# Opening phase reordered under a manual VectorE and ScalarE schedule with PE warm-up matmuls; square sums of the output projection deferred by one step

A Trainium2 kernel in Tile, reviewed for correctness before it was run.

## The reference

~~~python
import jax, jax.numpy as jnp
from jax import lax
import numpy as np
D_MODEL = 1024
BATCH = 1
SEQ = 1024
DEPTH = 1
DEC_BATCH = 8
DEC_SEQ = 4
PAST_LEN = 2048
PAGE_SIZE = 128
A_WIDTH = D_MODEL // 4
CONV_W = 3
HEAD_DIM = 64
N_Q = (D_MODEL // 2) // HEAD_DIM
N_KV = 2
Q_PER_KV = N_Q // N_KV
B_WIDTH = N_Q * HEAD_DIM
KV_WIDTH = N_KV * HEAD_DIM
WINDOW = 128
CHUNK = 128
C_GROUPS = 4
C_WIDTH = D_MODEL // 4
C_GDIM = C_WIDTH // C_GROUPS
N_BRANCH = 3
D_FF = 2816
FFN_CONV_W = 3
EPS = 1e-6
NEG = -1e30
SPLITS = (A_WIDTH, A_WIDTH, A_WIDTH, B_WIDTH, KV_WIDTH, KV_WIDTH, C_WIDTH, C_WIDTH, N_BRANCH * D_MODEL)
PROJ_WIDTH = sum(SPLITS)
SPLIT_IDX = tuple(int(s) for s in np.cumsum(SPLITS)[:-1])
kernel_name = 'hybrid_gated_conv_swa_chunkmlp_step'
def rmsnorm(x, g):
    xf = x.astype(jnp.float32)
    y = xf * lax.rsqrt(jnp.mean(xf * xf, axis=-1, keepdims=True) + EPS)
    return (y * g.astype(jnp.float32)).astype(x.dtype)
def causal_dwconv(z, prev, w, b=None):
    width = w.shape[0]
    t = z.shape[1]
    full = jnp.concatenate([prev.astype(z.dtype), z], axis=1)
    y = sum(w[i] * full[:, i:i + t] for i in range(width))
    if b is not None:
        y = y + b
    return y, full[:, full.shape[1] - (width - 1):]
def sink_softmax(s, sinks):
    sk = sinks.astype(jnp.float32)[..., None, None]
    m = jnp.maximum(jnp.max(s, axis=-1, keepdims=True), sk)
    p = jnp.exp(s - m)
    return p / (jnp.sum(p, axis=-1, keepdims=True) + jnp.exp(sk - m))
def window_attn_prompt(q, k, v, sinks):
    bsz, s_len = q.shape[0], q.shape[1]
    nb = s_len // WINDOW
    qb = q.reshape(bsz, nb, WINDOW, N_KV, Q_PER_KV, HEAD_DIM)
    kb = k.reshape(bsz, nb, WINDOW, N_KV, HEAD_DIM)
    vb = v.reshape(bsz, nb, WINDOW, N_KV, HEAD_DIM)
    kk = jnp.concatenate([jnp.concatenate([jnp.zeros_like(kb[:, :1]), kb[:, :-1]], axis=1), kb], axis=2)
    vv = jnp.concatenate([jnp.concatenate([jnp.zeros_like(vb[:, :1]), vb[:, :-1]], axis=1), vb], axis=2)
    s = jnp.einsum('bnqhgd,bnkhd->bnhgqk', qb, kk, preferred_element_type=jnp.float32) * (HEAD_DIM ** -0.5)
    i = jnp.arange(WINDOW)[:, None]
    j = jnp.arange(2 * WINDOW)[None, :]
    diff = i + WINDOW - j
    band = (diff >= 0) & (diff < WINDOW)
    has_prev = jnp.arange(nb)[:, None, None] > 0
    mask = band[None] & (has_prev | (j >= WINDOW)[None])
    p = sink_softmax(jnp.where(mask[None, :, None, None], s, NEG), sinks)
    o = jnp.einsum('bnhgqk,bnkhd->bnqhgd', p.astype(vv.dtype), vv)
    rows = min(WINDOW, s_len)
    return o.reshape(bsz, s_len, B_WIDTH), k[:, s_len - rows:], v[:, s_len - rows:]
def window_attn_sample(q, k, v, ck, cv, sinks):
    bsz, t = q.shape[0], q.shape[1]
    r = ck.shape[1]
    kk = jnp.concatenate([ck.astype(k.dtype), k], axis=1)
    vv = jnp.concatenate([cv.astype(v.dtype), v], axis=1)
    qg = q.reshape(bsz, t, N_KV, Q_PER_KV, HEAD_DIM)
    s = jnp.einsum('bqhgd,bkhd->bhgqk', qg, kk, preferred_element_type=jnp.float32) * (HEAD_DIM ** -0.5)
    diff = jnp.arange(t)[:, None] + r - jnp.arange(r + t)[None, :]
    mask = (diff >= 0) & (diff < WINDOW)
    p = sink_softmax(jnp.where(mask, s, NEG), sinks)
    o = jnp.einsum('bhgqk,bkhd->bqhgd', p.astype(vv.dtype), vv)
    return o.reshape(bsz, t, B_WIDTH), kk[:, t:], vv[:, t:]
def chunk_spatial_gate(u, v, w_s, b_s):
    L = v.shape[2]
    tri = jnp.tril(jnp.ones((L, L), dtype=bool))
    w = jnp.where(tri, w_s[:, :L, :L], jnp.zeros((), w_s.dtype))
    mixed = jnp.einsum('gts,bnsgc->bntgc', w, v) + b_s[:, :L].T[None, None, :, :, None]
    return u * mixed
def hybrid_layer(x, conv_a_prev, win_k, win_v, ffn_prev,
                 w_in, conv_a_w, sinks, w_s, b_s, g_v, w_ba, w_bb, w_bc, w_o,
                 g_pre, g_post, g_pre_f, g_post_f, w_up, conv_f_w, conv_f_b, w_down):
    bsz, t, _ = x.shape
    h = rmsnorm(x, g_pre)
    p = h @ w_in
    a_in, a_b, a_c, q, k, v, c_u, c_v, gates = jnp.split(p, SPLIT_IDX, axis=-1)
    za, conv_a_new = causal_dwconv(a_c * a_in, conv_a_prev, conv_a_w)
    ya = a_b * za
    q = q.reshape(bsz, t, N_Q, HEAD_DIM)
    k = k.reshape(bsz, t, N_KV, HEAD_DIM)
    v = v.reshape(bsz, t, N_KV, HEAD_DIM)
    if win_k is None:
        yb, k_new, v_new = window_attn_prompt(q, k, v, sinks)
    else:
        yb, k_new, v_new = window_attn_sample(q, k, v, win_k, win_v, sinks)
    L = min(t, CHUNK)
    n = t // L
    vn = rmsnorm(c_v, g_v)
    yc = chunk_spatial_gate(c_u.reshape(bsz, n, L, C_GROUPS, C_GDIM),
                            vn.reshape(bsz, n, L, C_GROUPS, C_GDIM), w_s, b_s).reshape(bsz, t, C_WIDTH)
    g = jax.nn.sigmoid(gates.astype(jnp.float32)).astype(x.dtype).reshape(bsz, t, N_BRANCH, D_MODEL)
    merged = g[:, :, 0] * (ya @ w_ba) + g[:, :, 1] * (yb @ w_bb) + g[:, :, 2] * (yc @ w_bc)
    x = x + rmsnorm(merged @ w_o, g_post)
    up = rmsnorm(x, g_pre_f) @ w_up
    upc, ffn_new = causal_dwconv(up, ffn_prev, conv_f_w, conv_f_b)
    fa, fb = jnp.split(upc, 2, axis=-1)
    x = x + rmsnorm((jax.nn.silu(fa) * fb) @ w_down, g_post_f)
    return x, conv_a_new, k_new, v_new, ffn_new, vn
def setup_inputs(seed: int = 0) -> dict:
    key = jax.random.key(seed)
    ks = iter(jax.random.split(key, 32))
    f32 = jnp.float32
    nrm = lambda shape, scale: jax.random.normal(next(ks), shape, f32) * scale
    win_rows = min(WINDOW, PAST_LEN)
    return {
        'x_prompt': nrm((BATCH, SEQ, D_MODEL), 1.0),
        'x_sample': nrm((DEC_BATCH, DEC_SEQ, D_MODEL), 1.0),
        'state_conv_a': nrm((DEPTH, DEC_BATCH, CONV_W - 1, A_WIDTH), 1.0),
        'cache_win_k': nrm((DEPTH, DEC_BATCH, win_rows, N_KV, HEAD_DIM), 1.0),
        'cache_win_v': nrm((DEPTH, DEC_BATCH, win_rows, N_KV, HEAD_DIM), 1.0),
        'state_ffn_conv': nrm((DEPTH, DEC_BATCH, FFN_CONV_W - 1, 2 * D_FF), 1.0),
        'w_in': nrm((DEPTH, D_MODEL, PROJ_WIDTH), D_MODEL ** -0.5),
        'conv_a_w': nrm((DEPTH, CONV_W, A_WIDTH), CONV_W ** -0.5),
        'attn_sinks': nrm((DEPTH, N_KV, Q_PER_KV), 1.0),
        'spatial_w': nrm((DEPTH, C_GROUPS, CHUNK, CHUNK), CHUNK ** -0.5),
        'spatial_b': 1.0 + nrm((DEPTH, C_GROUPS, CHUNK), 0.1),
        'g_v': 1.0 + nrm((DEPTH, C_WIDTH), 0.05),
        'w_branch_a': nrm((DEPTH, A_WIDTH, D_MODEL), A_WIDTH ** -0.5),
        'w_branch_b': nrm((DEPTH, B_WIDTH, D_MODEL), B_WIDTH ** -0.5),
        'w_branch_c': nrm((DEPTH, C_WIDTH, D_MODEL), C_WIDTH ** -0.5),
        'w_out': nrm((DEPTH, D_MODEL, D_MODEL), D_MODEL ** -0.5),
        'g_pre_mix': 1.0 + nrm((DEPTH, D_MODEL), 0.05),
        'g_post_mix': 1.0 + nrm((DEPTH, D_MODEL), 0.05),
        'g_pre_ffn': 1.0 + nrm((DEPTH, D_MODEL), 0.05),
        'g_post_ffn': 1.0 + nrm((DEPTH, D_MODEL), 0.05),
        'w_up': nrm((DEPTH, D_MODEL, 2 * D_FF), D_MODEL ** -0.5),
        'conv_ffn_w': nrm((DEPTH, FFN_CONV_W, 2 * D_FF), FFN_CONV_W ** -0.5),
        'conv_ffn_b': nrm((DEPTH, 2 * D_FF), 0.01),
        'w_down': nrm((DEPTH, D_FF, D_MODEL), D_FF ** -0.5),
    }
def reference(x_prompt, x_sample, state_conv_a, cache_win_k, cache_win_v, state_ffn_conv,
              w_in, conv_a_w, attn_sinks, spatial_w, spatial_b, g_v, w_branch_a, w_branch_b,
              w_branch_c, w_out, g_pre_mix, g_post_mix, g_pre_ffn, g_post_ffn, w_up,
              conv_ffn_w, conv_ffn_b, w_down):
    yp, ys = x_prompt, x_sample
    bp = x_prompt.shape[0]
    ca_p, wk_p, wv_p, ff_p = [], [], [], []
    ca_s, wk_s, wv_s, ff_s, cv_s = [], [], [], [], []
    for l in range(DEPTH):
        wts = (w_in[l], conv_a_w[l], attn_sinks[l], spatial_w[l], spatial_b[l], g_v[l],
               w_branch_a[l], w_branch_b[l], w_branch_c[l], w_out[l], g_pre_mix[l], g_post_mix[l],
               g_pre_ffn[l], g_post_ffn[l], w_up[l], conv_ffn_w[l], conv_ffn_b[l], w_down[l])
        zeros_a = jnp.zeros((bp, CONV_W - 1, A_WIDTH), yp.dtype)
        zeros_f = jnp.zeros((bp, FFN_CONV_W - 1, 2 * D_FF), yp.dtype)
        yp, ca, k_new, v_new, ff, _ = hybrid_layer(yp, zeros_a, None, None, zeros_f, *wts)
        ca_p.append(ca); wk_p.append(k_new); wv_p.append(v_new); ff_p.append(ff)
        ys, ca, k_new, v_new, ff, vn = hybrid_layer(ys, state_conv_a[l], cache_win_k[l], cache_win_v[l],
                                                    state_ffn_conv[l], *wts)
        ca_s.append(ca); wk_s.append(k_new); wv_s.append(v_new); ff_s.append(ff); cv_s.append(vn)
    return (yp, ys,
            jnp.stack(ca_p), jnp.stack(wk_p), jnp.stack(wv_p), jnp.stack(ff_p),
            jnp.stack(ca_s), jnp.stack(wk_s), jnp.stack(wv_s), jnp.stack(ff_s), jnp.stack(cv_s))
_drawn_inputs = setup_inputs
def setup_inputs(seed=0):
    import zlib
    import numpy as np
    out = dict(_drawn_inputs(seed))
    spreads = {}
    factors = {'attn_sinks': 7.746, 'conv_ffn_b': 7.18}
    for name, (base, spread) in spreads.items():
        noise = np.random.default_rng([zlib.crc32(name.encode()), seed]).standard_normal(out[name].shape)
        drawn = base * np.exp(spread * noise) if base else spread * noise
        out[name] = __import__('jax').numpy.asarray(drawn.astype(out[name].dtype))
    for name, factor in factors.items():
        out[name] = (out[name] * factor).astype(out[name].dtype)
    return out
~~~

## The kernel before

This version passed the check below.

Parts that the change does not touch are left out, as marked.

~~~python
from contextlib import ExitStack
import numpy as np
import concourse.bass as bass
import concourse.tile as tile
from concourse import bacc, mybir
from concourse.bass_utils import run_bass_kernel_spmd
from concourse.masks import make_identity
F32 = mybir.dt.float32
F32R = mybir.dt.float32r
AF = mybir.ActivationFunctionType
ALU = mybir.AluOpType
AX = mybir.AxisListType
PSUM = bass.MemoryType.PSUM
DRAM = bass.MemoryType.DRAM
P = 128
D = 1024
SEQ = 1024
NS = 32
T = SEQ + NS
CW = 352
CHUNKS = (0, 1, 2)
NKD = 8
NFF = 22
HALO = 2 + SEQ + 8 * 6
CONV = HALO - 2
EPS = 1e-6
NEG = -1e30
SCALE = 0.125
LAST = 16
DOWN = [(0, 4), (4, 8), (8, 12), (12, 16)]
PLAIN = 3
NC1 = 8 * 4 + 6 + 32 + 8 + 2
NCST = NC1 + 132 + 44
NCA = 768
def body(tc, i, o):
# ... lines 36 to 38 left out
    with top, tc.manual_schedule(engines={mybir.EngineType.PE}):
        open_pool = lambda st, name, **kw: st.enter_context(tc.tile_pool(name=name, **kw))
# ... lines 41 to 45 left out
        cst = fixed.tile([P, NCST], F32, name="cst")
        ident = fixed.tile([P, P], F32, name="ident")
        ones = fixed.tile([P, 1], F32, name="ones")
        nhalf = fixed.tile([P, 4], F32, name="nhalf")
        nsink = fixed.tile([P, 10], F32, name="nsink")
        R = fixed.tile([P, T], F32, name="R")
        Y = fixed.tile([P, 16, T], F32R, name="Y")
        M = fixed.tile([P, 8 * T], F32, name="M")
        M8 = M.rearrange("p (k t) -> p k t", k=8)
        Yf = Y.rearrange("p s t -> p (s t)")
        x2d = dram.tile([P, 8, T], F32, name="x2d")
        y2d = dram.tile([P, NFF, T], F32, name="y2d")
# ... lines 58 to 80 left out
        def sub(out, a, b, eng=dve):
            eng.tensor_tensor(out, a, b, op=ALU.subtract)
        def mm(out, lhsT, rhs, start, stop, more=False):
            pe.matmul(out, lhsT, rhs, start=start, stop=stop, skip_group_check=more)
        def sample(ap):
# ... lines 86 to 90 left out
        def bank():
# ... lines 92 to 94 left out
            return b[0].tile([P, 512], F32, name=b[1], tag=b[1]) if type(b) is tuple else b
        def aux():
            return psX.tile([P, 512], F32, name="aux", tag="aux")
        loads, raws, items, made, room = [], [], [], [], {}
        xraw, limit = [None], [1 << 30]
        def load(ahead):
            while len(raws) < min(ahead, len(loads)):
# ... lines 102 to 106 left out
                elif pair:
                    raw = xraw[0].tile([P, 4, P], F32, name="xraw", tag="xraw")
                else:
                    raw = stage.tile([P, 4, P], F32, name="raw", tag="raw")
                nc.sync.dma_start(raw[:, :n, :], src)
                raws.append(raw)
        def split(raw, n, where, eng):
            if where is None:
                wh = stage.tile([P, 4, P], F32R, name="wh", tag="wh")
                wl = stage.tile([P, 4, P], F32R, name="wl", tag="wl")
# ... lines 117 to 120 left out
            return wh, wl
        def make(ahead):
            while len(made) < min(ahead, limit[0], len(items)):
                need, _, fn = items[len(made)]
# ... lines 125 to 128 left out
        def add(src, nk, eng, where=None):
            for k0 in range(0, nk, 4):
                n = min(4, nk - k0)
                at = len(loads)
                loads.append((src[:, k0 : k0 + n, :], n, False))
                def fn(at=at, n=n, k0=k0):
                    raw, raws[at] = raws[at], None
                    to = where() if callable(where) else where
                    return split(raw, n, to and [t[:, k0 : k0 + n, :] for t in to], eng)
                items.append((at, n, fn))
        def add_pair(one, two):
            at = len(loads)
            for src in (one, two):
                for k0 in (0, 4):
                    loads.append((src[:, k0 : k0 + 4, :], 4, True))
            tmp = []
            def part(q):
                def fn():
                    if q == 2:
                        tmp.append(xraw[0].tile([P, 4, P], F32, name="xraw", tag="xraw"))
# ... lines 149 to 152 left out
                        tt(raws[at + 1], raws[at + 1], a11, ALU.subtract)
                    raw = tmp.pop() if q == 3 else raws[at + (0, 1, 0, None, 2, 3, 1)[q]]
                    return split(raw, 4, None, dve)
                return fn
            for q in range(7):
                items.append((at + min(3, q), 4, part(q)))
        taken = [0]
        def products(nk, hi, lo, evac, chunks=CHUNKS, cols=cc, pieces=None):
            ps = {}
            for pi, k0 in enumerate(range(0, nk, 4)):
                n = min(4, nk - k0)
                if pieces is None:
                    make(taken[0] + 3)
                    wh, wl = made[taken[0]]
                    assert items[taken[0]][1] == n
                    taken[0] += 1
                else:
                    make(pieces + pi + (1 if pieces < 6 else 3))
                    wh, wl = made[pieces + pi]
                for c in chunks:
                    cs = cols(c)
# ... lines 174 to 176 left out
                    for k in range(n):
                        first = k0 + k == 0
                        end = k0 + k == nk - 1
                        mm(t, wh[:, k, :], hi(k0 + k)[:, cs], first, False)
                        mm(t, wh[:, k, :], lo(k0 + k)[:, cs], False, False)
                        mm(t, wl[:, k, :], hi(k0 + k)[:, cs], False, end)
                    if k0 + n == nk:
                        evac(c, t)
                    yield
        HC = 264
        def halves(p):
            one, two = ((0, 1), (3, 2))[p]
            return slice(one * HC, (one + 1) * HC), slice(two * HC, (two + 1) * HC)
        def strassen(B, new, evac, parts=(0, 1)):
            acc = {}
            for q, (bank_, name) in enumerate(zip("XWXVXXV", ("11", "21", "T2", "T1", "T3", "T4", "22"))):
                make(taken[0] + 3)
                wh, wl = made[taken[0]]
                taken[0] += 1
                for p in parts:
                    first = q in (0, 1, 3)
                    if first:
                        acc[p, bank_] = new(bank_)
                    t = acc[p, bank_][:, :HC]
                    for k in range(4):
                        h, l = B(name, k, p)
                        mm(t, wh[:, k, :], h, first and k == 0, False, not first)
                        mm(t, wh[:, k, :], l, False, False, not first)
                        mm(t, wl[:, k, :], h, False, k == 3, not first)
                    evac(q, p, t)
                    yield
        home = [0, 1]
        def combo(n, h, p):
            return Yf[:, ((home[p] * 4 + n) * 2 + h) * 4 * HC :][:, : 4 * HC].rearrange("p (k t) -> p k t", k=4)
        def combos(X, p):
            one, two = halves(p)
            b11, b12, b21, b22 = X[:, 0:4, one], X[:, 0:4, two], X[:, 4:8, one], X[:, 4:8, two]
            def part(n, z):
                copy(combo(n, 0, p), z)
                sub(combo(n, 1, p), z, f32(combo(n, 0, p)))
            tt(b11, b12, b11, ALU.subtract)
            tt(b12, b22, b12, ALU.subtract)
            yield
            tt(b22, b22, b11, ALU.subtract)
            part(1, b22)
            yield
            part(0, b11)
            part(2, b12)
            yield
            tt(b21, b21, b22, ALU.subtract)
            part(3, b21)
        def drain(*units):
            for g in units:
                for _ in g:
                    pass
        def unit(*args, **kw):
            for _ in products(*args, **kw):
                pass
        def rstd_of(acc, out):
            parts = acc if type(acc) is list else [acc]
            if len(parts[0].shape) > 2:
                tt(acc[:, 0, :], acc[:, 0, :], acc[:, 1, :], ALU.add)
                parts = [acc[:, 0, :]]
            w = parts[0].shape[-1]
            nb = next(n for n in range(-(-w // P), w) if w % n == 0)
            bs = w // nb
            st = aux()[:bs, :nb]
            for j in range(nb):
                for q, part in enumerate(parts):
                    mm(st[:, j : j + 1], part[:, j * bs : (j + 1) * bs], ones, q == 0, q == len(parts) - 1)
            return factor_of([st], w, out)
        hold = [False]
        def factor_of(sums, w, out):
            bs = sums[0].shape[0]
            nb = w // bs
            v = fixed.tile([P, 4], F32, name="rs", bufs=4)[:bs, :nb]
            for j, st in enumerate(sums):
                dve.tensor_scalar(v[:, j : j + st.shape[1]], st, 1.0 / D, EPS, ALU.mult, ALU.add)
            pool.tensor_tensor(v, v, nhalf[:bs, :nb], op=ALU.pow)
            if hold[0]:
                u = fixed.tile([P, 4], F32, name="ru", bufs=2)[:bs, :nb]
                dve.tensor_copy(u, v)
                v = u
            def spread():
                bc = aux()[:, :w]
                for j in range(nb):
                    pe.transpose(bc[:, j * bs : (j + 1) * bs], v[:, j : j + 1].to_broadcast([bs, P]), ident[:bs, :bs])
                copy(out, bc)
                return bc
            return spread
        hp = open_pool(top, "hp", bufs=1)
        H = hp.tile([P, 16, T], F32R, name="H")
        Hhi, Hlo = (lambda k: H[:, k, :]), (lambda k: H[:, 8 + k, :])
        win = lambda u: i["win"][u]
        sigd = dram.tile([P, 24, T], F32, name="sigd")
        nc.scalar.dma_start(cst[:, :NC1], i["cst"][:, :NC1])
        dve.memset(nhalf, -0.5)
        dve.memset(ones, 1.0)
        warm = fixed.tile([P, 4], F32, name="warm")
        copy(warm, nhalf)
        make_identity(nc, ident)
        for u in range(3):
            add(win(16 + u), 8, dve, [Y[:, 8 + 2 * u + h, 0:1024].rearrange("p (k m) -> p k m", k=8) for h in range(2)])
        add(win(19), 8, dve)
        for u in range(20, 40, 2):
# ... lines 282 to 284 left out
        for u in range(3, 16):
            add(win(u), 8, pool)
        for n in range(8):
            add(i["wa"][n], 2, dve)
            add(i["wc"][n], 2, dve)
            add(i["wb"][n], 4, dve)
        whole = lambda t: [t[h][..., 0:1024].rearrange("p (k m) -> p k m", k=8) for h in range(2)]
        wow = len(items)
        w0 = []
        add(i["wo"][0], 8, dve, lambda: whole(w0[0]))
        for n in range(1, 8):
            add(i["wo"][n], 8, dve, whole([Y[:, 2 * n + h, :] for h in range(2)]))
        limit[0] = wow + 2
        upw = len(items)
        for j in range(2):
            for part in range(2):
                add(i["wu"][j + NFF * part], 8, dve, whole([Y[:, 4 * j + 2 * part + h, :] for h in range(2)]))
        for j in range(2, NFF):
            if PLAIN <= j < NFF - 1:
                add_pair(i["wu"][j], i["wu"][j + NFF])
                continue
            for part in range(2):
                add(i["wu"][j + NFF * part], 8, dve)
        for g0, g1 in DOWN:
            for n in range(8):
                add(i["wd"][n, :, g0:g1, :], g1 - g0, dve)
        lastw = len(items)
        Hf = H.rearrange("p s t -> p (s t)")
        nl = (NFF - LAST) * P
        rest_of = [Yf[:, 12 * T + nl * q :][:, :nl] for q in range(5)] + [Hf[:, nl * q :][:, :nl] for q in range(11)]
        for n in range(8):
            add(i["wd"][n, :, LAST:NFF, :], NFF - LAST, dve,
                [rest_of[2 * n + h].rearrange("p (k m) -> p k m", m=P) for h in range(2)])
        room[3] = R[:, 544:T]
        def load_x(c, k, n=2):
            nc.sync.dma_start(M8[:, k : k + n, cc(c)], i["x"][c, :, k : k + n, :])
        load(1)
        load_x(0, 0, 1)
        load_x(0, 1, 1)
        for k in (2, 4, 6):
            load_x(0, k)
        load(4)
        for c in (1, 2):
            for k in range(0, 8, 2):
                load_x(c, k)
        with ExitStack() as gs:
            psW = open_pool(gs, "psW", bufs=2, space=PSUM)
            wide = [psW]
            banks[:] = [(psA, "mm")] * 3 + [(psW, "wb")] * 2
            sg = open_pool(gs, "sg", bufs=1)
            def evac_gate(u):
                def f(c, ps):
                    s = sg.tile([P, CW], F32, name="g", bufs=3)
                    act.activation(s, ps, AF.Sigmoid)
                    nc.scalar.dma_start(sigd[:, u - 16, cc(c)], s)
                return f
            def first(c, steps):
                for u in range(3):
                    unit(8, Hhi, Hlo, evac_gate(16 + u), (c,), pieces=2 * u)
                    steps[u]()
            def normed(c):
                for k0, n in ((0, 1), (1, 1), (2, 2), (4, 2), (6, 2)) if c == 0 else ((0, 2), (2, 2), (4, 2), (6, 2)):
                    x = M8[:, k0 : k0 + n, cc(c)]
                    for k in range(k0, k0 + n):
                        m = M8[:, k, cc(c)]
                        dve.scalar_tensor_tensor(m, m, g_pre[:, k : k + 1], R[:, cc(c)], ALU.mult, ALU.mult)
                    h, l = H[:, k0 : k0 + n, cc(c)], H[:, 8 + k0 : 8 + k0 + n, cc(c)]
                    copy(h, x)
                    sub(l, x, f32(h))
            later = {}
            def end(c):
                later[c]()
                normed(c)
            nothing = lambda: None
            with tc.tile_pool(name="su", bufs=1) as su:
                def start(c):
                    acc = su.tile([P, 2, CW], F32, name="acc", bufs=2)
                    for k in range(0, 8, 2):
                        sq = su.tile([P, 2, CW], F32, name="sq", bufs=2) if k else acc
                        act.activation(sq, M8[:, k : k + 2, cc(c)], AF.Square)
                        if k:
                            tt(acc, acc, sq, ALU.add)
                    later[c] = rstd_of([acc[:, 0, :], acc[:, 1, :]], R[:, cc(c)])
                make(2)
                start(0)
                end(0)
                start(1)
                make(4)
                first(0, [lambda: end(1), lambda: start(2), lambda: end(2)])
            sx = open_pool(gs, "sx", bufs=7, reuse_waits="tile")
            xraw[0] = sx
            first(1, [nothing] * 3)
            drain(combos(M8, 0))
            first(2, [nothing] * 3)
            taken[0] = 6
            unit(8, Hhi, Hlo, evac_gate(19))
            drain(combos(M8, 1))
            banks[3:] = []
            ring = [M[:, 528 * r : 528 * (r + 1)] for r in range(16)]
            used = [0]
            new = lambda b: {"X": psA, "V": psX, "W": wide[0]}[b].tile(
                [P, 512], F32, name={"X": "mm", "V": "aux", "W": "wb"}[b], tag={"X": "mm", "V": "aux", "W": "wb"}[b])
            def evac_pair(u):
                g = {}
                def f(q, p, t):
                    if q == 0:
                        for n in range(2):
# ... lines 392 to 394 left out
                    c11, c12, c21, c22 = (g[n, p][:, h] for n in range(2) for h in (one, two))
                    store = lambda n: nc.scalar.dma_start(sigd[:, u + n - 16, 528 * p : 528 * (p + 1)], g[n, p])
                    if q == 0:
                        copy(c11, t)
# ... lines 399 to 407 left out
                    if q == 5:
                        act.activation(c21, t, AF.Sigmoid)
                        act.activation(c22, c22, AF.Sigmoid)
                        store(1)
                    if q == 6:
                        tt(c12, t, c12, ALU.add)
                        act.activation(g[0, p], g[0, p], AF.Sigmoid)
                        store(0)
                return f
# ... lines 417 to 422 left out
            for u in range(20, 40, 2):
                for _ in strassen(B, new, evac_pair(u)):
                    pass
        vT = M[:, 0:T]
        cvT = M[:, T : 3 * T].rearrange("p (j t) -> p j t", j=2)
        A = [M[:, 3168 + HALO * j : 3168 + HALO * (j + 1)] for j in range(2)]
        Z = M[:, 5316 : 5316 + HALO]
        S = [M[:, 6390 + 1024 * s : 6390 + 1024 * (s + 1)] for s in range(2)]
        with tc.tile_pool(name="pa", bufs=1) as pa, tc.tile_pool(name="psS", bufs=1, space=PSUM) as psS:
            ca = pa.tile([P, NCA], F32, name="ca")
# ... lines 433 to 435 left out
            wth = pa.tile([P, 4, P], F32R, name="wth")
            wtl = pa.tile([P, 4, P], F32R, name="wtl")
            wss = pa.tile([NS, 4, NS], F32, name="wss")
            ks = pa.tile([P, NS], F32, name="ks")
            qs = pa.tile([P, 4, NS], F32, name="qs")
            vs = pa.tile([NS, P], F32, name="vs")
            vns = pa.tile([NS, 256], F32, name="vns")
            cax = pa.tile([P, 2, 18], F32, name="cax")
            ptx = pa.tile([P, 2, 512], F32R, name="ptx")
            pts = [Y[:, 8, 0:1024].rearrange("p (h t) -> p h t", h=2),
                   Y[:, 9, 0:1024].rearrange("p (h t) -> p h t", h=2), ptx]
            def evac_v(c, ps):
                copy(vT[:, cc(c)], ps)
                if c == 2:
                    nc.sync.dma_start(o["vx"], vT[:, 896:T])
            def evac_cv(j):
                def f(c, ps):
                    copy(cvT[:, j, cc(c)], ps)
                return f
            def evac_k(c, ps):
# ... lines 456 to 463 left out
                if c == 2:
                    copy(ks, kf[:, 320:352])
                    nc.sync.dma_start(o["kx"], cvT[:, 1, 896:T])
            def evac_q(j):
                def f(c, ps):
# ... lines 469 to 533 left out
            def vnorm(src, rows, out, gain):
                ss = pa.tile([P, 1], F32, name="ssv", bufs=2)[:rows]
                rs = pa.tile([P, 1], F32, name="rsv", bufs=2)[:rows]
# ... lines 537 to 540 left out
            def mix(n):
# ... lines 542 to 547 left out
                vnh = pa.tile([P, 2, P], F32R, name="vnh")
                vnl = pa.tile([P, 2, P], F32R, name="vnl")
# ... lines 550 to 582 left out
            def attend(n, jp):
# ... lines 584 to 586 left out
                sp = psS.tile([P, 4, 256], F32, name="sp")
# ... lines 588 to 590 left out
                ng, l, es, mx = (pa.tile([P, 4], F32, name=nm, bufs=2) for nm in ("ng", "l", "es", "mx"))
# ... lines 592 to 639 left out
            def attend_sample():
# ... lines 641 to 646 left out
                for g in range(2):
# ... lines 648 to 656 left out
                    ng, l, es, mx = (pa.tile([P, 1], F32, name=nm, bufs=2) for nm in ("ngs", "ls", "ess", "mxs"))
# ... lines 658 to 667 left out
                    for p in range(3):
# ... lines 669 to 677 left out
                        for b in range(nb):
                            c0 = (4 * p + b) * P + 64 * g
                            v = vc[:, c0 : c0 + 64] if p < 2 else vs[:, 64 * g : 64 * g + 64]
                            mm(yo, v, ph[:rows, b * P : (b + 1) * P], p == 0 and b == 0, p == 2)
                    y = room[h, 1024:1152].rearrange("p (j t) -> p j t", j=4)
                    copy(y, yo.rearrange("p (j t) -> p j t", j=4))
                    copy(Y[h, 0:4, blk], y)
                    sub(Y[h, 4:8, blk], y, f32(Y[h, 0:4, blk]))
            wraw = S[0][:, 0:512].rearrange("p (g t) -> p g t", g=4)
            nc.sync.dma_start(wss, i["wss"])
            nc.sync.dma_start(wraw, i["wst"])
            nc.sync.dma_start(ca, i["ca"])
            nc.sync.dma_start(cst[:, NC1:], i["cst"][:, NC1:])
            dve.tensor_scalar_mul(nsink, sinks, -1.0)
            pool.affine_select(wraw, wraw, pattern=[[0, 4], [1, P]],
                               compare_op=ALU.is_ge, fill=0.0, base=0, channel_multiplier=-1)
            copy(wth, wraw)
            sub(wtl, wraw, f32(wth))
            pool.affine_select(wss, wss, pattern=[[0, 4], [1, NS]],
                               compare_op=ALU.is_ge, fill=0.0, base=0, channel_multiplier=-1)
            def flow(*evacs):
                for ev in evacs:
                    if ev in halos:
                        halo_a(halos[ev])
                    yield from products(8, Hhi, Hlo, ev)
            halos = {}
            for _ in flow(evac_v, evac_cv(0), evac_k, evac_q(0), evac_q(1)):
                pass
            ac = [evac_ac(j) for j in range(2)]
            halos = {ac[j]: j for j in range(2)}
            w = flow(evac_q(2), evac_q(3), evac_cv(1), evac_ain(0), ac[0], evac_ain(1), ac[1])
            drawn = 0
            def draw(n):
                nonlocal drawn
                while drawn < n:
                    next(w, None)
                    drawn += 1
            draw(1)
            live, mixed = {}, {}
            for a in range(18):
                goal = lambda q: min(42, 1 + -(-(3 * a + q) * 82 // 105))
                if a < 16:
                    n, jp = a % 8, a // 8
                    live[a] = attend(n, jp)
                    next(live[a])
                    if not jp:
                        values(n)
                    else:
                        mixed[a] = mix(n)
                        next(mixed[a])
                draw(goal(1))
                if a > 1:
                    next(live[a - 2], None)
                draw(goal(2))
                if a and a < 17:
                    next(live[a - 1])
                draw(goal(3))
                if a - 1 in mixed:
                    next(mixed[a - 1], None)
            draw(43)
            ws = attend_sample()
            next(ws)
            ms = mix_sample()
            next(ms)
            slots = {3: 1, 12: 1, 13: 1, 14: 1, 15: 1, 16: 1, 19: 1, 20: 1, 21: 2, 22: 4}
            for t, _ in enumerate(flow(evac_cu(0), evac_cu(1), evac_ab(0), evac_ab(1))):
                if t == 2:
                    next(ms, None)
                for _ in range(slots.get(t, 0)):
                    next(ws, None)
            for _ in ws:
                pass
        psB = open_pool(top, "psB", bufs=2, space=PSUM)
        banks[:] = [(psA, "mm")] * 3 + [(psB, "wb")] * 2
        wide[0], xraw[0] = psB, None
        pw = ExitStack()
        w0.append(open_pool(pw, "pw", bufs=1).tile([P, 2, 1024], F32R, name="w0").rearrange("p h m -> h p m"))
        with tc.tile_pool(name="pb", bufs=1) as pb:
            sig = {}
            def load_g(n):
                for b in (0, 2, 1):
                    for c in CHUNKS:
                        s = sig[b, n, c] = pb.tile([P, CW], F32, name="sig", tag="sig", bufs=12)
                        nc.sync.dma_start(s, sigd[:, 8 * b + n, cc(c)])
            def evac_y(b, n):
                def f(c, ps):
                    m, s = M8[:, n, cc(c)], sig.pop((b, n, c))
                    if b == 0:
                        tt(m, ps, s, ALU.mult)
                        return
                    tt(s, ps, s, ALU.mult)
                    last = tt(m, m, s, ALU.add, pool)
                    if n == 1 and b == 1 and c == 2:
                        with tc.issue_after(last.ins):
                            nc.scalar.dma_start(o["wk"], i["ck"][:, 4:, :])
                            nc.scalar.dma_start(o["wv"], i["cv"][:, 4:, :])
                    if b == 1:
                        copy(H[:, n, cc(c)], m)
                        sub(H[:, 8 + n, cc(c)], m, f32(H[:, n, cc(c)]))
                return f
            for n in range(8):
                load_g(n)
                unit(2, lambda k: Y[:, 12 + k, :], lambda k: Y[:, 14 + k, :], evac_y(0, n))
                unit(2, lambda k: Y[:, 8 + k, :], lambda k: Y[:, 10 + k, :], evac_y(2, n))
                unit(4, lambda k: Y[:, k, :], lambda k: Y[:, 4 + k, :], evac_y(1, n))
        pcs = ExitStack()
        pc = open_pool(pcs, "pc", bufs=1)
        sums = {}
        def evac_o(n, acc):
            def f(c, ps):
                act.activation(M8[:, n, cc(c)], ps, AF.Identity, scale=g_post[:, n : n + 1])
                if c == 2:
                    if n == 0:
                        act.activation(acc, ps, AF.Square)
                        return
                    sq = pc.tile([P, CW], F32, name="sq", bufs=1)
                    act.activation(sq, ps, AF.Square)
                    tt(acc, acc, sq, ALU.add)
                elif n < 2:
                    act.activation(acc[:, n, :], ps, AF.Square)
                else:
                    if n % 2 == 0:
                        sums[c] = pc.tile([P, 2, CW], F32, name="sq2", bufs=1)
                    act.activation(sums[c][:, n % 2, :], ps, AF.Square)
                    if n % 2:
                        tt(acc, acc, sums[c], ALU.add)
            return f
        def load_xr(c, n, xr, queue=nc.sync):
            queue.dma_start(xr, i["x"][c, :, n : n + 2, :])
        def chain(c, acc, rs, xr, acc2, sq, fill):
            def wait(n):
                return [None] * n
            queue = nc.sync if c < 2 else nc.scalar
            yield
            spread = rstd_of(acc, rs)
            next(fill, None)
            yield from wait(2)
            spread()
            for n in range(0, 8, 2):
                m = M8[:, n : n + 2, cc(c)]
                tt(m, m, rs.unsqueeze(1).to_broadcast([P, 2, CW]), ALU.mult)
                tt(m, m, xr[n // 2], ALU.add)
                queue.dma_start(x2d[:, n : n + 2, cc(c)], m)
                if c == 2 and n < 4:
                    load_xr(c, n + 4, xr[n // 2], queue)
                for q in range(2):
                    if n == 0:
                        act.activation(acc2[:, q, :], m[:, q, :], AF.Square)
                    else:
                        act.activation(sq[q], m[:, q, :], AF.Square)
                if n:
                    for q in range(2):
                        tt(acc2[:, q, :], acc2[:, q, :], sq[q], ALU.add)
                yield
            yield from wait(3)
            spread = rstd_of([acc2[:, 0, :], acc2[:, 1, :]], R[:, cc(c)])
            next(fill, None)
            yield from wait(2)
            spread()
            def scale(n):
                for k in range(n, n + 2):
                    x = M8[:, k, cc(c)]
                    dve.scalar_tensor_tensor(x, x, g_pre_f[:, k : k + 1], R[:, cc(c)], ALU.mult, ALU.mult)
            scale(0)
            for n in range(0, 8, 2):
                h, l, m = H[:, n : n + 2, cc(c)], H[:, 8 + n : 10 + n, cc(c)], M8[:, n : n + 2, cc(c)]
                copy(h, m)
                if n < 6:
                    scale(n + 2)
                sub(l, m, f32(h))
                if n == 2:
                    yield
        limit[0] = upw + 2
        steps = []
        order = ExitStack()
        order.enter_context(tc.manual_schedule(engines={mybir.EngineType.DVE}))
        hold[0] = True
        for c in CHUNKS:
            if c < 2:
                xr = [pc.tile([P, 2, CW], F32, name="xr", bufs=4) for _ in range(4)]
                for n in range(0, 8, 2):
                    load_xr(c, n, xr[n // 2])
            acc = pc.tile([P, 2, CW], F32, name="acc") if c < 2 else R[:, cc(2)]
            for n in range(8):
                for _ in products(8, Hhi, Hlo, evac_o(n, acc), (c,), pieces=wow + 2 * n):
                    for step in steps:
                        next(step, None)
                if c == 2 and n < 4:
                    limit[0] = upw + 2 * n + 2 if n < 3 else 1 << 30
                    make(min(limit[0], upw + 8))
            if c < 2:
                pair = lambda name, **kw: pc.tile([P, 2, CW], F32, name=name, **kw)
                sq = pair("sq3")
                steps.append(chain(c, acc, pc.tile([P, CW], F32, name="rs"), xr, pair("acc2"),
                                   [sq[:, 0, :], sq[:, 1, :]], iter(())))
        pcs.close()
        pw.close()
        taken[0] = upw + 8
        home[:] = [1, 0]
        us = ExitStack()
        with us:
            up = open_pool(us, "up", bufs=1)
            sff = up.tile([P, 44, 8, 2], F32, name="sff")
            nc.scalar.dma_start(sff, i["sff"])
            U = [up.tile([P, HALO], F32, name=f"U{j}") for j in range(4)]
            for u in U:
                pool.memset(u[:, 0:2], 0.0)
            fx = R[:, 0:792].rearrange("p (f i) -> p f i", i=18)
            def cz():
                return up.tile([P, CONV], F32, name="cz", bufs=3)
            def tile_of(j, part):
                return j + NFF * part, U[(2 * j + part) % 4]
            def old(f, u):
                pool.tensor_copy(sample(u[:, 1026:HALO])[:, :, 0:2], sff[:, f])
            def evac_u(u):
                def f(c, ps):
                    if c < 2:
                        copy(u[:, 2 + c * CW : 2 + (c + 1) * CW], ps)
                        return
                    copy(u[:, 706:1026], ps[:, :320])
                    copy(sample(u[:, 1026:HALO])[:, :, 2:6], four(ps[:, 320:352]))
                return f
            def evac_up(j):
                us_ = [tile_of(j, part)[1] for part in range(2)]
                held = {}
                def to(n, one, p):
                    u, k = us_[n], (0 if one else 1) if p == 0 else (3 if one else 2)
                    if k < 3:
                        return [(u[:, 2 + k * HC : 2 + (k + 1) * HC], lambda t: t)]
                    return [(u[:, 794:1026], lambda t: t[:, :232]),
                            (sample(u[:, 1026:HALO])[:, :, 2:6], lambda t: four(t[:, 232:HC]))]
                def put(dst, t, plus):
                    for d, of in dst:
# ... lines 911 to 914 left out
                def f(q, p, t):
                    if q < 2:
                        put(to(0, True, p), t, q)
                    if q in (2, 6):
                        put(to(0, False, p), t, q == 6)
                    if q == 3:
                        held[p] = t
                    if q == 4:
                        put(to(1, False, p), t, False)
                        put(to(1, False, p), held[p], True)
                    if q == 5:
                        put(to(1, True, p), t, False)
                return f
            def conv(f, u):
                pool.tensor_copy(fx[:, f, 0:2], u[:, 1024:1026])
                pool.tensor_copy(fx[:, f, 2:18].rearrange("p (b i) -> p b i", i=2), sample(u[:, 1026:HALO])[:, :, 4:6])
                z = cz()
                act.activation(z, u[:, 0:CONV], AF.Identity, bias=cbf[:, f : f + 1], scale=cwf[:, f, 0:1])
                for s in (1, 2):
                    dve.scalar_tensor_tensor(z, u[:, s : s + CONV], cwf[:, f, s : s + 1], z, ALU.mult, ALU.add)
# ... lines 935 to 937 left out
            def act_pair(j):
                za = conv(*tile_of(j, 0))
                zb = conv(*tile_of(j, 1))
                act.activation(za, za, AF.Silu)
                tt(za[:, :SEQ], za[:, :SEQ], zb[:, :SEQ], ALU.mult)
                tt(four(za[:, SEQ:T]), rest(za), rest(zb), ALU.mult)
                nc.scalar.dma_start(y2d[:, j, :], za[:, :T])
            def up_unit(j, part, chunks, **kw):
                f, u = tile_of(j, part)
                if 0 in chunks:
                    old(f, u)
                return products(8, Hhi, Hlo, evac_u(u), chunks, **kw)
            bx, by, bz = (cz() for _ in range(3))
            fold = lambda b: b[:, 0:704].rearrange("p (k t) -> p k t", k=2)
            xr = [fold(bx), fold(by)]
            load_xr(2, 0, xr[0])
            load_xr(2, 2, xr[1])
            sums0 = combos(M8, 0)
            steps.append(chain(2, [R[:, cc(2)]], bx[:, 704:1056], xr * 2, fold(bz),
                               [by[:, 704:1056], bz[:, 704:1056]], sums0))
            for c in CHUNKS:
                if c == 2:
                    drain(*steps, sums0)
                for j in range(2):
                    for part in range(2):
# ... lines 963 to 994 left out
            def load_y(k):
# ... lines 996 to 998 left out
                sub(l, f32(l), f32(h))
            def down(k0, k1, then):
                then = iter(then)
                for n in range(8):
# ... lines 1003 to 1020 left out
        with tc.tile_pool(name="pl", bufs=1) as pl:
            ends = (0, 400, 800, T)
            def square_l(n, c, acc, m, w):
# ... lines 1024 to 1026 left out
                sq = pl.tile([P, 400], F32, name="esq", bufs=3)[:, :w]
# ... lines 1028 to 1033 left out
            def final(c, cs, acc):
                w = cs.stop - cs.start
                rs = pl.tile([P, 400], F32, name="ers", bufs=2)[:, :w]
# ... lines 1037 to 1057 left out
            for c in CHUNKS:
                cs = slice(ends[c], ends[c + 1])
                w = cs.stop - cs.start
                acc = pl.tile([P, 400], F32, name="eacc", bufs=2)[:, :w]
                xrs[c] = []
                for n, k in ((0, 2), (2, 2), (4, 2), (6, 2)):
                    xr = pl.tile([P, 800], F32, name="exr", bufs=4)[:, : k * w].rearrange("p (k t) -> p k t", k=k)
# ... lines 1065 to 1086 left out
def kernel(x_prompt, x_sample, state_conv_a, cache_win_k, cache_win_v, state_ffn_conv,
# ... lines 1088 to 1090 left out
    A = np.ascontiguousarray
# ... lines 1092 to 1094 left out
    ins["x"] = A(x.reshape(3, CW, 8, P).transpose(0, 3, 2, 1))
    def tiles(w):
        k, n = w.shape
        return A(w.reshape(k // P, P, n // P, P).transpose(2, 1, 0, 3))
# ... lines 1099 to 1150 left out
    ia = {n: nc.dram_tensor(f"in_{n}", a.shape, F32, kind="ExternalInput").ap() for n, a in ins.items()}
    oa = {n: nc.dram_tensor(f"out_{n}", s, F32, kind="ExternalOutput").ap() for n, s in outs.items()}
# ... lines 1153 to 1169 left out
~~~

## The change

The change shortens the start of the kernel. It splits the first x loads over two queues, warms TensorE with identity matmuls, and fixes the order of VectorE and ScalarE so that the RMS norm of each chunk overlaps the first gate products. In the output projection every squared tile is added to its accumulator one evacuation later, so that VectorE does not wait on the ScalarE square just issued. The norm chain defers its square sums in the same way, and the cache copies are tied to a ScalarE instruction on the queue that issues them.

~~~diff
--- before.py
+++ after.py
@@ -224,12 +224,8 @@
             part(2, b12)
             yield
             tt(b21, b21, b22, ALU.subtract)
             part(3, b21)
-        def drain(*units):
-            for g in units:
-                for _ in g:
-                    pass
         def unit(*args, **kw):
             for _ in products(*args, **kw):
                 pass
         def rstd_of(acc, out):
@@ -244,9 +240,9 @@
             for j in range(nb):
                 for q, part in enumerate(parts):
                     mm(st[:, j : j + 1], part[:, j * bs : (j + 1) * bs], ones, q == 0, q == len(parts) - 1)
             return factor_of([st], w, out)
-        hold = [False]
+        hold = [True]
         def factor_of(sums, w, out):
             bs = sums[0].shape[0]
             nb = w // bs
             v = fixed.tile([P, 4], F32, name="rs", bufs=4)[:bs, :nb]
@@ -268,9 +264,8 @@
         H = hp.tile([P, 16, T], F32R, name="H")
         Hhi, Hlo = (lambda k: H[:, k, :]), (lambda k: H[:, 8 + k, :])
         win = lambda u: i["win"][u]
         sigd = dram.tile([P, 24, T], F32, name="sigd")
-        nc.scalar.dma_start(cst[:, :NC1], i["cst"][:, :NC1])
         dve.memset(nhalf, -0.5)
         dve.memset(ones, 1.0)
         warm = fixed.tile([P, 4], F32, name="warm")
         copy(warm, nhalf)
@@ -315,15 +310,15 @@
         for n in range(8):
             add(i["wd"][n, :, LAST:NFF, :], NFF - LAST, dve,
                 [rest_of[2 * n + h].rearrange("p (k m) -> p k m", m=P) for h in range(2)])
         room[3] = R[:, 544:T]
-        def load_x(c, k, n=2):
-            nc.sync.dma_start(M8[:, k : k + n, cc(c)], i["x"][c, :, k : k + n, :])
-        load(1)
-        load_x(0, 0, 1)
-        load_x(0, 1, 1)
-        for k in (2, 4, 6):
-            load_x(0, k)
+        def load_x(c, k, queue=nc.sync):
+            queue.dma_start(M8[:, k : k + 2, cc(c)], i["x"][c, :, k : k + 2, :])
+        for k in (2, 6):
+            load_x(0, k, nc.scalar)
+        nc.scalar.dma_start(cst[:, :NC1], i["cst"][:, :NC1])
+        load_x(0, 0)
+        load_x(0, 4)
         load(4)
         for c in (1, 2):
             for k in range(0, 8, 2):
                 load_x(c, k)
@@ -331,55 +326,90 @@
             psW = open_pool(gs, "psW", bufs=2, space=PSUM)
             wide = [psW]
             banks[:] = [(psA, "mm")] * 3 + [(psW, "wb")] * 2
             sg = open_pool(gs, "sg", bufs=1)
+            order = ExitStack()
+            order.enter_context(tc.manual_schedule(engines={mybir.EngineType.DVE, mybir.EngineType.Activation}))
+            warmth = aux()
             def evac_gate(u):
                 def f(c, ps):
                     s = sg.tile([P, CW], F32, name="g", bufs=3)
                     act.activation(s, ps, AF.Sigmoid)
                     nc.scalar.dma_start(sigd[:, u - 16, cc(c)], s)
                 return f
-            def first(c, steps):
-                for u in range(3):
-                    unit(8, Hhi, Hlo, evac_gate(16 + u), (c,), pieces=2 * u)
-                    steps[u]()
+            def first(c, u):
+                return products(8, Hhi, Hlo, evac_gate(16 + u), (c,), pieces=2 * u)
+            def drain(*units):
+                for g in units:
+                    for _ in g:
+                        pass
             def normed(c):
-                for k0, n in ((0, 1), (1, 1), (2, 2), (4, 2), (6, 2)) if c == 0 else ((0, 2), (2, 2), (4, 2), (6, 2)):
-                    x = M8[:, k0 : k0 + n, cc(c)]
-                    for k in range(k0, k0 + n):
+                def scale(p):
+                    for k in (2 * p, 2 * p + 1):
                         m = M8[:, k, cc(c)]
                         dve.scalar_tensor_tensor(m, m, g_pre[:, k : k + 1], R[:, cc(c)], ALU.mult, ALU.mult)
-                    h, l = H[:, k0 : k0 + n, cc(c)], H[:, 8 + k0 : 8 + k0 + n, cc(c)]
+                def part(p):
+                    x, h, l = M8[:, 2 * p : 2 * p + 2, cc(c)], H[:, 2 * p : 2 * p + 2, cc(c)], H[:, 8 + 2 * p : 10 + 2 * p, cc(c)]
                     copy(h, x)
+                    if p < 3:
+                        scale(p + 1)
                     sub(l, x, f32(h))
-            later = {}
-            def end(c):
-                later[c]()
-                normed(c)
-            nothing = lambda: None
+                scale(0)
+                for p in range(4):
+                    part(p)
+                    yield
             with tc.tile_pool(name="su", bufs=1) as su:
-                def start(c):
-                    acc = su.tile([P, 2, CW], F32, name="acc", bufs=2)
+                def squares(c):
+                    r = []
                     for k in range(0, 8, 2):
-                        sq = su.tile([P, 2, CW], F32, name="sq", bufs=2) if k else acc
-                        act.activation(sq, M8[:, k : k + 2, cc(c)], AF.Square)
-                        if k:
-                            tt(acc, acc, sq, ALU.add)
-                    later[c] = rstd_of([acc[:, 0, :], acc[:, 1, :]], R[:, cc(c)])
-                make(2)
-                start(0)
-                end(0)
-                start(1)
+                        r.append(su.tile([P, 2, CW], F32, name="sq", bufs=8))
+                        act.activation(r[-1], M8[:, k : k + 2, cc(c)], AF.Square)
+                    return r
+                def add(tiles):
+                    for t in tiles[1:]:
+                        tt(tiles[0], tiles[0], t, ALU.add)
+                    return [tiles[0][:, q, :] for q in range(2)]
+                for q in range(24):
+                    mm(warmth[:, 0:P], ident, ident, True, True)
+                acc0 = add(squares(0))
                 make(4)
-                first(0, [lambda: end(1), lambda: start(2), lambda: end(2)])
+                spread0 = rstd_of(acc0, R[:, cc(0)])
+                acc1 = add(squares(1))
+                spread0()
+                n0, n1, n2 = (normed(c) for c in CHUNKS)
+                next(n0)
+                next(n0)
+                spread1 = rstd_of(acc1, R[:, cc(1)])
+                sq = squares(2)
+                drain(n0)
+                g = first(0, 0)
+                next(g)
+                spread1()
+                drain(g)
+                make(6)
+                next(n1)
+                next(n1)
+                drain(first(0, 1), n1)
+                acc2 = add(sq)
+                drain(first(0, 2), first(1, 0))
+                spread2 = rstd_of(acc2, R[:, cc(2)])
+                make(8)
+                g = first(1, 1)
+                next(g)
+                spread2()
+                drain(g)
+                next(n2)
+                next(n2)
+                drain(first(1, 2), n2)
             sx = open_pool(gs, "sx", bufs=7, reuse_waits="tile")
             xraw[0] = sx
-            first(1, [nothing] * 3)
             drain(combos(M8, 0))
-            first(2, [nothing] * 3)
+            drain(*(first(2, u) for u in range(3)))
             taken[0] = 6
             unit(8, Hhi, Hlo, evac_gate(19))
             drain(combos(M8, 1))
+            order.close()
+            hold[0] = False
             banks[3:] = []
             ring = [M[:, 528 * r : 528 * (r + 1)] for r in range(16)]
             used = [0]
             new = lambda b: {"X": psA, "V": psX, "W": wide[0]}[b].tile(
@@ -765,15 +795,15 @@
                     if b == 0:
                         tt(m, ps, s, ALU.mult)
                         return
                     tt(s, ps, s, ALU.mult)
-                    last = tt(m, m, s, ALU.add, pool)
-                    if n == 1 and b == 1 and c == 2:
-                        with tc.issue_after(last.ins):
-                            nc.scalar.dma_start(o["wk"], i["ck"][:, 4:, :])
-                            nc.scalar.dma_start(o["wv"], i["cv"][:, 4:, :])
+                    tt(m, m, s, ALU.add, pool)
                     if b == 1:
-                        copy(H[:, n, cc(c)], m)
+                        last = act.activation(H[:, n, cc(c)], m, AF.Copy)
+                        if n == 1 and c == 2:
+                            with tc.issue_after(last.ins):
+                                nc.scalar.dma_start(o["wk"], i["ck"][:, 4:, :])
+                                nc.scalar.dma_start(o["wv"], i["cv"][:, 4:, :])
                         sub(H[:, 8 + n, cc(c)], m, f32(H[:, n, cc(c)]))
                 return f
             for n in range(8):
                 load_g(n)
@@ -781,55 +811,51 @@
                 unit(2, lambda k: Y[:, 8 + k, :], lambda k: Y[:, 10 + k, :], evac_y(2, n))
                 unit(4, lambda k: Y[:, k, :], lambda k: Y[:, 4 + k, :], evac_y(1, n))
         pcs = ExitStack()
         pc = open_pool(pcs, "pc", bufs=1)
-        sums = {}
+        late = []
+        def flush():
+            while late:
+                tt(*late.pop())
         def evac_o(n, acc):
             def f(c, ps):
                 act.activation(M8[:, n, cc(c)], ps, AF.Identity, scale=g_post[:, n : n + 1])
-                if c == 2:
-                    if n == 0:
-                        act.activation(acc, ps, AF.Square)
-                        return
-                    sq = pc.tile([P, CW], F32, name="sq", bufs=1)
-                    act.activation(sq, ps, AF.Square)
-                    tt(acc, acc, sq, ALU.add)
-                elif n < 2:
-                    act.activation(acc[:, n, :], ps, AF.Square)
-                else:
-                    if n % 2 == 0:
-                        sums[c] = pc.tile([P, 2, CW], F32, name="sq2", bufs=1)
-                    act.activation(sums[c][:, n % 2, :], ps, AF.Square)
-                    if n % 2:
-                        tt(acc, acc, sums[c], ALU.add)
+                if n == 0:
+                    act.activation(acc, ps, AF.Square)
+                    return
+                sq = pc.tile([P, CW], F32, name="sq", bufs=3)
+                act.activation(sq, ps, AF.Square)
+                flush()
+                late.append((acc, acc, sq, ALU.add))
             return f
         def load_xr(c, n, xr, queue=nc.sync):
             queue.dma_start(xr, i["x"][c, :, n : n + 2, :])
         def chain(c, acc, rs, xr, acc2, sq, fill):
             def wait(n):
                 return [None] * n
             queue = nc.sync if c < 2 else nc.scalar
+            flush()
             yield
             spread = rstd_of(acc, rs)
             next(fill, None)
             yield from wait(2)
             spread()
+            def add_squares():
+                for q in range(2):
+                    tt(acc2[:, q, :], acc2[:, q, :], sq[q], ALU.add)
             for n in range(0, 8, 2):
                 m = M8[:, n : n + 2, cc(c)]
                 tt(m, m, rs.unsqueeze(1).to_broadcast([P, 2, CW]), ALU.mult)
                 tt(m, m, xr[n // 2], ALU.add)
                 queue.dma_start(x2d[:, n : n + 2, cc(c)], m)
                 if c == 2 and n < 4:
                     load_xr(c, n + 4, xr[n // 2], queue)
+                if n > 2:
+                    add_squares()
                 for q in range(2):
-                    if n == 0:
-                        act.activation(acc2[:, q, :], m[:, q, :], AF.Square)
-                    else:
-                        act.activation(sq[q], m[:, q, :], AF.Square)
-                if n:
-                    for q in range(2):
-                        tt(acc2[:, q, :], acc2[:, q, :], sq[q], ALU.add)
+                    act.activation(sq[q] if n else acc2[:, q, :], m[:, q, :], AF.Square)
                 yield
+            add_squares()
             yield from wait(3)
             spread = rstd_of([acc2[:, 0, :], acc2[:, 1, :]], R[:, cc(c)])
             next(fill, None)
             yield from wait(2)
@@ -856,9 +882,9 @@
             if c < 2:
                 xr = [pc.tile([P, 2, CW], F32, name="xr", bufs=4) for _ in range(4)]
                 for n in range(0, 8, 2):
                     load_xr(c, n, xr[n // 2])
-            acc = pc.tile([P, 2, CW], F32, name="acc") if c < 2 else R[:, cc(2)]
+            acc = pc.tile([P, CW], F32, name="acc") if c < 2 else R[:, cc(2)]
             for n in range(8):
                 for _ in products(8, Hhi, Hlo, evac_o(n, acc), (c,), pieces=wow + 2 * n):
                     for step in steps:
                         next(step, None)
@@ -867,10 +893,11 @@
                     make(min(limit[0], upw + 8))
             if c < 2:
                 pair = lambda name, **kw: pc.tile([P, 2, CW], F32, name=name, **kw)
                 sq = pair("sq3")
-                steps.append(chain(c, acc, pc.tile([P, CW], F32, name="rs"), xr, pair("acc2"),
+                steps.append(chain(c, [acc], pc.tile([P, CW], F32, name="rs"), xr, pair("acc2"),
                                    [sq[:, 0, :], sq[:, 1, :]], iter(())))
+        flush()
         pcs.close()
         pw.close()
         taken[0] = upw + 8
         home[:] = [1, 0]
~~~

## The check

The check is the build for the chip, then a run in the instruction-level simulator with its race detector on. The run must end, and the outputs must be finite and agree with the reference within bounds. The ways it can end:

A. it passes
B. a data race: two accesses to the same memory (SBUF, PSUM or DRAM) that nothing orders, a PSUM bank conflict among them
C. a semaphore race: a wait that different increments can meet, or an increment or clear that is not ordered with a wait and can change what the wait sees
D. deadlock or hang: instructions wait on each other for ever, whether the build finds the cycle, the simulator stops, or the run times out
E. NaN or inf turns up in an output or on the way
F. wrong values: finite, but they differ from the reference by more than the check allows
G. a read of memory that was never written or still holds another tile's data, or an access out of bounds
H. the build refuses the kernel: no space, an operand or instruction that the hardware rules do not allow, or a check of the builder such as low-precision accumulation
I. the chip stops the program with an error

## The review, before the run

**Deadlock under manual order.** With PE, DVE and ACT in code order, a cycle needs an instruction that waits for a slot freed by a later-traced one.
- `sq` (`bufs=8`): chunks 0 and 1 fill eight slots. `squares(2)` reuses chunk 0's slots, whose last reader is the matmul in `rstd_of(acc0, ...)`, traced earlier.
- `aux`: `warmth` has only 24 PE writes. Each `st` is read inside `rstd_of` and each `bc` inside `spread`, so none stays open across another.
- `ru` (`bufs=2`): `spread0()` is traced before `rstd_of(acc1, ...)`, and `spread1()` before `rstd_of(acc2, ...)`.
- Gate banks: `next(g); spread1(); drain(g)` leaves one product bank open. The transposes go to `aux`, a different pool.
- Stage `wh`/`wl`: `make(8)` holds items 6 and 7 until unit 19, whose `make(9)` needs a third slot. The earlier version already held three there.

**Output projection.** `acc` has one slot. Chunk 1's first write (evacuation of n=0) is traced before chunk 0's `rstd_of` read on the chain's second `next`. The earlier version had the same inversion. ScalarE is not manual there, and the `st` matmul waits only on earlier work, including the flush on the chain's first `next`. No cycle forms.

**Deferred adds.** Squares 1 to 6 are flushed by the following evacuation. Square 7 is flushed by the next chain's first `next`, or for chunk 2 by `flush()` before `pcs.close()`. `late` never holds more than one entry. `sq` with `bufs=3` is enough, because the add of tile n is traced at evacuation n+1. In `chain`, the squares of n=2, 4 and 6 are added at n=4, at n=6 and after the loop. None is lost or doubled, and the yield count is unchanged.

**Norm data order.** `squares(c)` is traced before `normed(c)` scales M8 in place. `scale(p + 1)` between `copy(h, x)` and `sub(l, x, f32(h))` touches other k. n0, n1 and n2 are drained before `first` reads their chunk. `combos(M8, 0)` covers columns 0:528 after n1. `combos(M8, 1)` overwrites the weights in Y only after `first(2, u)`.

**R reuse.** `room[3] = R[:, 544:T]` overlaps columns written by `spread1()`. If it holds raw piece 3, `make(4)` consumes that piece first. Both accesses are to the tile R, so they are tracked.

**Space.** `su` grows to 8 × 2816 = 22528 bytes, and with `sg` (4224) the total is 26752. The old `pc` plus `pw` took about 33.5 KB on the same base, so this fits. The new `pc` is smaller than the old one. `sx` opens after `su` closes.

**Names.** The inner `add(tiles)` replaces the weight-queue `add`, but every visible weight is queued before that point. `drain` is defined before its first use and stays in scope for `drain(*steps, sums0)`.

**Uninitialised reads and operands.** Chunk 0 gets k = 0, 2, 4, 6. `cst` is loaded before `g_pre` is read. `ident` is built before the warm-up. The fp32 128×128 product stays within one bank. `[acc]` takes the list path of `rstd_of`, with 352 = 4 × 88.

**Cache copies.** `last` is now a ScalarE activation and the DMAs are on the ScalarE queue, so the ordering edge applies. It points backwards and cannot form a cycle.

**Numerics.** Only the order of the square sums changes.

**Least trusted place.** `make(8)` runs while `xraw[0]` is still None. If loading looks ahead to load 8, the first pair piece, it must stop there. The guard would be in the omitted lines before `elif pair:`. The later reset `xraw[0] = psB, None` style assignment (`wide[0], xraw[0] = psB, None`) makes sense only with such a guard. Without it the build would crash.

A 85%, B 2%, C 1%, D 5%, E 0.5%, F 2%, G 1%, H 3%, I 0.5%.

Forecast: A.

## The result

The version passed the check. It also gave the right result on a Trainium2 chip.

## Why

**Three engines in code order.** The opening block now runs VectorE and ScalarE, as well as TensorE, in the order of the code. Such an order can only lock where an instruction waits for something that comes later in the code. The data waits in this block all point backwards. `copy(h, x)` waits for the scale traced before it, and `sub(l, x, f32(h))` waits for that copy. The transposes in `spread1()` wait for a column made in `rstd_of(acc1, ...)`.

**Square tiles.** `squares(0)` and `squares(1)` take four tiles each, which fills the eight slots of `sq`. The waiter is `squares(2)`, which needs chunk 0's four slots. Their last readers are the adds of `add(squares(0))` and, for the accumulating tile, the matmuls of `rstd_of(acc0, R[:, cc(0)])`. Both stand earlier in the code. Had all three calls of `squares` stood above the first `add`, the third call's ScalarE writes would have waited for adds that come later. That alone need not lock, since those adds need only the earlier squares. That order was not run.

**An inverted slot wait.** In the output projection `acc` has one slot. `products` yields twice per output tile, and it calls `evac` before the second yield. The waiter is chunk 1's Square into the new `acc` at n=0, which comes first in the code. The holder is chunk 0's `acc`, whose last reader is the matmul in the chain's second step, later in the code.

That matmul does not need the waiting Square. It needs chunk 0's squares and the add flushed on the chain's first step, after the first piece. ScalarE is not in manual order here. The product matmuls ahead of it on TensorE were traced before that Square. The earlier version had the same inversion and passed. The `xr` loads of chunk 1 are inverted too: they are traced before chunk 0's chain reads the four old `xr` tiles. The change left them as they were.

**Deferred adds.** At n=0 the square goes straight into `acc`. Each later evacuation flushes the previous tile before it appends its own, so `late` holds one entry. The seventh add of chunks 0 and 1 is flushed on the first step of that chunk's own chain, before its `rstd_of`.

For chunk 2, `flush()` stands before `pcs.close()`. Without that line the add would be issued by the chunk 2 chain, after the pool of its `sq` had closed. This was not run.

In `chain`, the squares for n=2 and n=4 are added at n=4 and n=6, and those for n=6 after the loop. The guard `if n > 2:` matters. With `if n:` the step at n=2 would read `sq` before anything had been written to it for that chunk. With the add placed after the new square, the n=2 squares would be lost. Neither was run.

**Shared memory in R and Y.** `room[3] = R[:, 544:T]` overlaps columns 544 to 703, which `spread1()` writes. `make(4)` stands before it. `combos(M8, 0)` fills Y slots 0 to 7, while the gate weights lie in slots 8 to 13. `combos(M8, 1)`, which fills slots 8 to 15, comes after `first(2, u)`.

**Warm-up and names.** `warmth` is written with start and stop both set, and never read. The inner `add(tiles)` rebinds the name of the weight queue's `add`, after all its visible uses.

**Not settled.** `make(8)` runs while `xraw[0]` is still None. The pass shows that no pair tile was requested there, but not whether a guard or a short look-ahead prevented it. No run with a part left out is shown, so the weight of each ordering rests on reading the code.

## On a chip

The chip run gave the right result, but the simulator pass does not tell whether the 24 identity matmuls bring TensorE out of its slow clock in time: the Trainium skill's page "TensorE: Matmul & The Clock Gate" says the activity window runs freely and its phase at kernel start varies. No timing of either version is shown, so the gain rests on nothing shown.

## The review in hindsight

The forecast was right. The deciding step was the one on `acc`. The review saw that chunk 1's first write "is traced before chunk 0's `rstd_of` read on the chain's second `next`", then checked that the matmul holding the slot waits only on earlier work. Its account of `late`, one entry at most with the last one flushed before `pcs.close()`, closed a risk that the change brought in; the inversion of `acc` was there before.

One step was loose. It says of chunk 0's four `sq` slots that their "last reader is the matmul in `rstd_of(acc0, ...)`". That holds only for `tiles[0]`. The other three end with the VectorE adds in `add(squares(0))`. Both are traced before `squares(2)`, so the conclusion stands.

The place it trusted least, `make(8)` with `xraw[0]` None, was fairly left conditional. The pass shows that it does no harm.

## What to carry to other kernels

When more engines are put into code order, list every slot that is used again and place its waiter and its holder's last access, a read or a write, in code order. Where that access comes later, check that nothing on its path needs the waiter. When an accumulation is deferred by one step, follow the first, second and last trips by hand, and find the line that flushes the last entry before its pool closes.
